# A change to a kernel

A Trainium2 kernel in Tile. Each change is traced through the code before it is run; then its result is given, and at the end why.

## The inputs

From the reference program:

~~~python
D_MODEL = 1024
BATCH = 1
SEQ = 256
DEPTH = 2
FOURIER_WIDTH = D_MODEL // 2
FOURIER_GROUPS = 4
CONV_WIDTH = D_MODEL // 2
CONV_KERNEL = 31
HEAD_DIM = 64
N_Q_HEADS = D_MODEL // HEAD_DIM
N_KV_HEADS = N_Q_HEADS // 4
WINDOW = 128
BLOCK = 128
ROPE_THETA = 10000.0
N_EXPERTS = 16
EXPERT_FF = D_MODEL
CAPACITY_FACTOR = 2
EPS = 1e-6
N_EVEN = (DEPTH + 1) // 2
N_ODD = DEPTH // 2
F32 = jnp.float32
DEPTH_2 = 1
GRID_W = 64
CTX_LEN = 256
N_MIX_GROUPS = 4
D_GROUP = D_MODEL // N_MIX_GROUPS
D_MIX = N_MIX_GROUPS * D_GROUP
A_HEADS = 4
A_QK = 32
A_V = D_GROUP // A_HEADS
Q_BLOCK = 128
ROPE_BASE = 10000.0
B_HEADS = 4
B_DIM = D_GROUP // B_HEADS
WIN_R = 8
WIN_C = 16
POOL_SIZES = (2, 4, 8, 16)
POOL_CH = D_GROUP // len(POOL_SIZES)
HY_CH = D_GROUP
HY_ORDER = 2
HY_SHORT = 3
HY_BANDS = 16
HY_EMB = 1 + 2 * HY_BANDS
HY_HIDDEN = 64
HY_SIN_FREQ = 1.0
HY_MIN_DECAY = math.log(1e-2) / 1.5
HY_MAX_DECAY = math.log(1e-2) / 0.3
N_EXPERT_GROUPS = 4
TOPK_GROUPS = 1
TOP_K = 2
def setup_inputs(seed=0):
    out = dict(first_inputs(seed))
    for name, value in second_inputs(seed + 1).items():
        if name != "x":
            out[name + "_2"] = value
    return out
def setup_inputs(seed=0):
    import zlib
    import numpy as np
    out = dict(_drawn_inputs(seed))
    spreads = {}
    factors = {'mix_norm_g': 8.0,
     'ffn_norm_g': 3.786,
     'conv_b': 3.47,
     'conv_ln_g': 8.0,
     'conv_ln_b': 8.0,
     'attn_sink': 8.0,
     'router_b': 8.0,
     'b_rpb_2': 34.04,
     'a_lambda_2': 3.678,
     'pool_scale_2': 2.865}
    for name, (base, spread) in spreads.items():
        noise = np.random.default_rng([zlib.crc32(name.encode()), seed]).standard_normal(out[name].shape)
        drawn = base * np.exp(spread * noise) if base else spread * noise
        out[name] = jnp.asarray(drawn.astype(out[name].dtype))
    for name, factor in factors.items():
        out[name] = (out[name] * factor).astype(out[name].dtype)
    return out
~~~

## The kernel

This version passes the check below. Parts that the changes do not touch are left out, as marked.

~~~python
import math
from contextlib import ExitStack, contextmanager
import numpy as np
import concourse.bass as bass
import concourse.tile as tile
from concourse import mybir
from concourse._compat import with_exitstack
F32 = mybir.dt.float32
BF16 = mybir.dt.bfloat16
I32 = mybir.dt.int32
U32 = mybir.dt.uint32
AF = mybir.ActivationFunctionType
# ... lines 13 to 15 left out
D = 1024
S = 256
E = 16
# ... lines 19 to 30 left out
        self.at, self.n, self.parts = {}, 0, []
# ... lines 32 to 36 left out
        self.at[name] = (self.n, w)
# ... lines 38 to 120 left out
def tap_pack(i):
# ... lines 122 to 129 left out
    p.add("ts", ks)
# ... lines 131 to 228 left out
        self.tiles = tiles
# ... lines 230 to 234 left out
        self.tiles, self.freed = {}, set()
# ... lines 236 to 259 left out
    live = [list(g) if isinstance(g, tuple) else [g, 1] for g in gens]
# ... lines 261 to 272 left out
def trunk_kernel(ctx: ExitStack, tc: tile.TileContext, I: dict, O: dict):
# ... lines 274 to 276 left out
    ring = ctx.enter_context(tc.tile_pool(name="ring", bufs=RING))
# ... lines 278 to 326 left out
    def experts(l, lo=0, hi=E):
# ... lines 328 to 362 left out
    for e in range(E):
# ... lines 364 to 472 left out
    def fill(n=1):
        while n and fillers:
# ... lines 475 to 478 left out
            except StopIteration:
                fillers.pop(0)
# ... lines 481 to 501 left out
        A.activation(spare, after, AF.Sqrt, scale=0.0)
# ... lines 503 to 560 left out
    def add_gated(acc, gb, b, h, pool, ss, tag, bufs=2):
# ... lines 562 to 637 left out
    def mixer0():
        L0 = l0_consts()
        with tc.tile_pool(name="m0", bufs=1, reuse_waits="tile") as wk, ExitStack() as inner:
# ... lines 641 to 652 left out
            for dst, nm, j in ((kc[:, 0], "tc", 0), (kc[:, 1], "tc", 1), (ks[:, 0], "ts", 0), (ks[:, 1], "ts", 1), (kb, "tb0", 0)):
# ... lines 654 to 696 left out
            wb = inner.enter_context(tc.tile_pool(name="m0b", bufs=1, reuse_waits="tile"))
            Y = [wb.tile([128, 512], F32, name=f"Y{f}") for f in range(4)]
            for j in range(2):
                re, im = U[j], U[2 + j]
                t = wb.tile([128, 512], F32, name="yt", bufs=2)
                V.tensor_tensor(Y[j], re, kc[:, j], op=OP.mult)
                V.tensor_tensor(t, im, ks[:, j], op=OP.mult)
                V.tensor_tensor(Y[j], Y[j], t, op=OP.subtract)
                t = wb.tile([128, 512], F32, name="yt", bufs=2)
                V.tensor_tensor(Y[2 + j], im, kb if j == 0 else kc[:, 1], op=OP.mult)
                V.tensor_tensor(t, re, ks[:, j], op=OP.mult)
                V.tensor_tensor(Y[2 + j], Y[2 + j], t, op=OP.add)
# ... lines 709 to 728 left out
            for b in range(2):
                p = bank()
                T.matmul(p, cv("ones", 0, 1), cb, start=True, stop=False)
                for f in (0, 2, 1, 3):
                    T.matmul(p, inv[:, f, b * 128:(b + 1) * 128], Y[f], start=False, stop=f == 3)
# ... lines 734 to 767 left out
            gb = gate_rows([wb.tile([128, 512], F32, name=f"Y{h}") for h in range(2)], gqs[0, 0])
# ... lines 769 to 812 left out
    def moe_ec(l, ss, side=None, last=None):
        shsc, gq = ada[l, 1], gqs[l, 1]
        with tc.tile_pool(name=f"moe{l}", bufs=1, reuse_waits="tile") as wk:
# ... lines 816 to 848 left out
            afs = [wk.tile([16, S], F32, name="hid", bufs=2) for _ in range(2)]
# ... lines 850 to 861 left out
            bd = wk.tile([128, D], F32, name="Y")[:16, :512].rearrange("p (a b) -> p a b", a=16)
# ... lines 863 to 891 left out
            for g in range(4):
                Y = wk.tile([128, D], F32, name="Y")
                gT = wk.tile([128, S], F32, name="gT")
                V.tensor_scalar(gT, cv("iota_r"), cc[:, 16 + g:17 + g], None, op0=OP.is_equal)
                for j in range(4):
# ... lines 897 to 901 left out
                    if e == E - 1:
                        table_of_roots(sg[0:1, 0:1])
                    pu = proj32(("up", l, e), lambda kt: xg[:, kt, 32 * j:32 * j + 32])
                    hid = wk.tile([128, 256], F32, name="hid", bufs=2)
                    V.tensor_tensor(hid, pu[:, :256], sg, op=OP.mult)
                    pt = bank()
                    for h in range(2):
                        T.transpose(pt[:, h * 128:(h + 1) * 128], hid[:, h * 128:(h + 1) * 128], ident)
# ... lines 910 to 912 left out
                    for q in range(4):
                        V.scalar_tensor_tensor(Y[32 * j:32 * j + 32, q * 256:(q + 1) * 256], pd[32 * q:32 * q + 32, :256],
# ... lines 915 to 923 left out
                for b in range(2):
                    for h in range(2):
                        p = bank()
                        T.matmul(p, gT[:, b * 128:(b + 1) * 128], Y[:, h * 512:(h + 1) * 512], start=True, stop=True)
# ... lines 928 to 961 left out
    def mixer1(ss, rope):
        sn, cs, maskb, idb, nsink = rope
        with tc.tile_pool(name="m1", bufs=1, reuse_waits="tile") as wk:
# ... lines 965 to 1040 left out
            def values(k):
# ... lines 1042 to 1046 left out
                for u in range(2):
                    e = P.pop((k, u))
# ... lines 1049 to 1160 left out
    def mixer2(ss, ss2, spec, hcT, kT, va, bk, bv, lam):
        hkc, hks, hkb = spec["kc"], spec["ks"], spec["kb"]
        with tc.tile_pool(name="m2", bufs=1, reuse_waits="tile") as wk:
# ... lines 1164 to 1240 left out
            def attention_a():
# ... lines 1242 to 1266 left out
                for t in range(4):
                    softmax(scores(*steps[t]), *steps[t])
                    yield
                    attend(po, es.pop(steps[t]), va, *steps[t])
# ... lines 1271 to 1291 left out
            def attention_b():
# ... lines 1293 to 1316 left out
                for t in range(4):
# ... lines 1318 to 1320 left out
                    attend(po, es.pop(steps[t]), bv, *steps[t])
# ... lines 1322 to 1329 left out
            def short(g, j0):
                p = yield from g
                for j in range(2):
                    c = j0 + j
                    ws = vv("hsw")[:, 3 * c:3 * c + 3]
                    A.activation(hs[:, c], p[:, j], AF.Identity, bias=vv("hsb")[:, c:c + 1], scale=ws[:, 1:2])
                    V.scalar_tensor_tensor(hs[:, c, 1:], p[:, j, :255], ws[:, 0:1], hs[:, c, 1:], op0=OP.mult, op1=OP.add)
                    V.scalar_tensor_tensor(hs[:, c, :255], p[:, j, 1:], ws[:, 2:3], hs[:, c, :255], op0=OP.mult, op1=OP.add)
# ... lines 1338 to 1358 left out
            def hyena():
# ... lines 1360 to 1391 left out
                Y = yield from spectrum(tok[:, 0], 0)
# ... lines 1393 to 1395 left out
                for b in range(2):
                    for f in range(4):
                        T.matmul(p[:, b * 256:(b + 1) * 256], inv[:, f, b * 128:(b + 1) * 128], Y[f], start=f == 0, stop=f == 3)
                V.tensor_tensor(tok[:, 1], tok[:, 1], p.rearrange("p (b c) -> p b c", b=2), op=OP.mult)
                yield
                Y = yield from spectrum(tok[:, 1], 1)
                yield
                p = bank()
                for j in range(2):
                    for f in range(4):
                        T.matmul(p[:, j * 256:(j + 1) * 256], Y[f][:, j * 128:(j + 1) * 128], inv[:, f], start=f == 0, stop=f == 3)
# ... lines 1407 to 1437 left out
    def moe2(ss):
        shsc = ada[2, 1]
        with tc.tile_pool(name="moe2", bufs=1, reuse_waits="tile") as wk:
# ... lines 1441 to 1493 left out
            T.matmul(p[:, 32:48], cv("ones"), one[:, 0], start=True, stop=False)
            T.matmul(p[:, 32:48], cv("ones"), one[:, 1], start=False, stop=True)
            V.scalar_tensor_tensor(rank.rearrange("p b e -> p (b e)"), p[:, :32], 1.0, one.rearrange("p b e -> p (b e)"),
                                   op0=OP.add, op1=OP.mult)
            V.tensor_scalar(rank, rank, -1.0, None, op0=OP.add)
            V.tensor_copy(cnt, p[:, 32:48])
            V.tensor_tensor(gates, sc, one, op=OP.mult)
            V.tensor_reduce(den, gates, axis=AX.X, op=OP.add)
            V.reciprocal(den, den)
            V.tensor_tensor(gates, gates, den[:, :, None].to_broadcast([128, 2, 16]), op=OP.mult)
            ssf = small.tile([128, 2, 2], F32, name="ss")
            tail = []
            @contextmanager
            def in_turn():
                with ExitStack() as held:
                    if tail:
                        held.enter_context(tc.issue_after(tail[-1].ins))
                    yield
            def scatter(sT, Y, k):
                for b in range(2):
                    for h in range(2):
                        p = bank()
                        last = T.matmul(p, sT[:k, b * 128:(b + 1) * 128], Y[:k, h * 512:(h + 1) * 512], start=True, stop=True)
                        V.tensor_tensor(x[:, b, h * 512:(h + 1) * 512], x[:, b, h * 512:(h + 1) * 512], p, op=OP.add)
                return last
            def place(name, shape, t):
                n = t.get("own", "")
                return wk.tile(shape, F32, name=name + n, bufs=1 if n else 2)
            def take(cols_, t, w=64):
                m = w * len(cols_)
                oh = t["oh"] = place("oh", [128, 2, 128], {})
                xg = t["xg"] = place("xg", [128, 8, 128], {})
                it = cv("iota_r")[:, :w]
                for b in range(2):
                    for i, (sl, _) in enumerate(cols_):
                        V.tensor_scalar(oh[:, b, w * i:w * i + w], it, sl[:, b:b + 1], None, op0=OP.is_equal)
                for d4 in range(2):
                    p = bank()
                    for j in range(4):
                        dt = 4 * d4 + j
                        for b in range(2):
                            last = T.matmul(p[:, j * 128:j * 128 + m], n[:, b, dt * 128:(dt + 1) * 128], oh[:, b, :m], start=b == 0, stop=b == 1)
                    for j in range(4):
                        dt = 4 * d4 + j
                        if j % 2:
                            A.activation(xg[:, dt, :m], p[:, j * 128:j * 128 + m], AF.Identity,
                                         bias=shsc[:, 0, dt:dt + 1], scale=shsc[:, 1, dt:dt + 1])
                        else:
                            V.tensor_scalar(xg[:, dt, :m], p[:, j * 128:j * 128 + m], shsc[:, 1, dt:dt + 1],
                                            shsc[:, 0, dt:dt + 1], op0=OP.mult, op1=OP.add)
                return last
            def way_back(cols_, t, w=64):
                m = w * len(cols_)
                og, sT = place("ohg", [128, 2, 128], {}), place("sT", [128, S], t)
                t["sT"] = sT
                it = cv("iota_r")[:, :w]
                for b in range(2):
                    for i, (sl, gt) in enumerate(cols_):
                        t["last"] = V.tensor_scalar(og[:, b, w * i:w * i + w], it, sl[:, b:b + 1], gt[:, b:b + 1],
                                            op0=OP.is_equal, op1=OP.mult)
                p = bank()
                for b in range(2):
                    last = T.transpose(p[:m, b * 128:(b + 1) * 128], og[:, b, :m], ident)
                A.copy(sT[:m], p[:m, :256])
                return last
            def mlp(e, t, i, get=None):
                c, xg, last = slice(64 * i, 64 * i + 64), t["xg"], None
                rows = [slice(64 * h, 64 * h + 64) for h in range(2)]
                weights = get or (lambda nm: [st.get(((nm, e), k)) for k in range(2)])
                def up(nm):
                    w = weights(nm)
                    p = bank("u", 3)
                    for kt in range(8):
                        for h in range(2):
                            last = T.matmul(p[rows[h], :256], xg[:, kt, c], w[kt // 4][:, kt % 4, h * 256:(h + 1) * 256], start=kt == 0, stop=kt == 7)
                    if get is None:
                        free((nm, e), 2)
                    return p, last
                pg, last = up("w1")
                sg = wk.tile([128, 256], F32, name="sg", bufs=2)
                A.activation(sg, pg[:, :256], AF.Silu)
                yield last
                pu, last = up("w3")
                hid = wk.tile([128, 256], F32, name="hid", bufs=2)
                V.tensor_tensor(hid, pu[:, :256], sg, op=OP.mult)
                yield last
                pt = bank()
                for j in range(2):
                    last = T.transpose(pt[:, j * 128:(j + 1) * 128], hid[:, j * 128:(j + 1) * 128], ident)
                hidT = wk.tile([128, 2, 128], F32, name="hidT", bufs=2)
                A.copy(hidT, pt[:, :256])
                if e is None:
                    table_of_roots(hidT[0:1, 0, 0:1])
                yield last
                w = weights("w2")
                pd = bank()
                for kt in range(4):
                    for h in range(2):
                        last = T.matmul(pd[rows[h]], hidT[:, kt % 2, rows[kt // 2]], w[kt // 2][:, kt % 2, h * 512:(h + 1) * 512], start=kt == 0, stop=kt == 3)
                if get is None:
                    free(("w2", e), 2)
                gq2 = gqs[2, 1]
                if "Y" not in t:
                    t["Y"] = place("Y", [128, D], t)
                for h in range(2):
                    V.tensor_tensor(t["Y"][c, h * 512:(h + 1) * 512], pd[rows[h]], gq2[rows[h]], op=OP.mult)
                yield last
            keys = wk.tile([128, 3, 16], F32, name="keys")
            top = small.tile([128, 8], F32, name="top")
            at = wk.tile([128, 8], F32, name="jobat")
            jk = wk.tile([128, 8], F32, name="jobk")
            je = wk.tile([128, 8], F32, name="jobe")
            ji = wk.tile([1, 16], I32, name="jobi")
            def job_slots(j):
                rs = small.tile([128, 2, 2], F32, name="jobrs")
                oe = small.tile([128, 16], F32, name="em")
                both_ = wk.tile([128, 2, 2, 16], F32, name="jobsel")
                V.tensor_scalar(oe, cv("iota_r")[:, :16], je[:, j:j + 1], None, op0=OP.is_equal)
                for k, src in enumerate((rank, gates)):
                    V.tensor_tensor(both_[:, k], src, oe[:, None, :].to_broadcast([128, 2, 16]), op=OP.mult)
                    V.tensor_reduce(rs[:, k], both_[:, k], axis=AX.X, op=OP.add)
                V.tensor_scalar(rs[:, 0], rs[:, 0], jk[:, j:j + 1], None, op0=OP.subtract)
                return [(rs[:, 0], rs[:, 1])]
            def job_weights(j):
                e = nc.values_load(ji[0:1, j:j + 1], engines=(mybir.EngineType.SP,), min_val=0, max_val=15,
                                   skip_runtime_bounds_check_because="held between 0 and 15 above")
                def load(nm):
                    t = ring.tile([128, 2 * SLOT], F32, name="w")
                    v = I[f"moe_{nm}_2"].rearrange("e p i k n -> p e (i k n)")
                    nc.sync.dma_start(t, v[:, bass.ds(e, 1)].rearrange("p e n -> p (e n)"))
                    return [w.rearrange("p (a b) -> p a b", a=2 if nm == "w2" else 4) for w in (t[:, :SLOT], t[:, SLOT:])]
# ... lines 1625 to 1631 stand in the diff
                run(mlp(None, t, 0, ws))
                scatter(t["sT"], t["Y"], 64)
            def jobs(j=1):
                if j == JOBS:
                    return
                with tc.If(n_jobs > j):
                    job(j)
                    jobs(j + 1)
            def both_of(e0):
                return [(rank[:, :, e], gates[:, :, e]) for e in (e0, e0 + 1)]
            banks.close()
            pair_ps.append(ctx.enter_context(tc.tile_pool(name="ps2", bufs=5, space=PSUM)))
            ts = {0: {}}
            take(both_of(0), ts[0])
            way_back(both_of(0), ts[0])
            queue_behind.append(ts[0]["last"])
            fill(99)
            for k in range(3):
                V.scalar_tensor_tensor(keys[:, k], cnt, 64.5 + 64 * k, cv("iota_r")[:, 256 - 48 + 16 * k:256 - 32 + 16 * k], op0=OP.is_gt, op1=OP.mult)
            V.max(top, keys.rearrange("p k e -> p (k e)"))
            V.tensor_scalar(at, top, 0.0, None, op0=OP.is_gt)
            V.tensor_reduce(jk[:, 0:1], at, axis=AX.X, op=OP.add)
            V.tensor_copy(ji[:, 8:9], jk[0:1, 0:1])
            V.tensor_scalar(je, top, 224.0, None, op0=OP.is_ge)
            V.scalar_tensor_tensor(jk, top, 240.0, je, op0=OP.is_ge, op1=OP.add)
            V.tensor_scalar(je, top, -208.0, None, op0=OP.add)
            V.scalar_tensor_tensor(je, jk, -16.0, je, op0=OP.mult, op1=OP.add)
            V.tensor_scalar(je, je, 0.0, 15.0, op0=OP.max, op1=OP.min)
            V.tensor_scalar(jk, jk, 64.0, 64.0, op0=OP.mult, op1=OP.add)
            V.tensor_copy(ji[:, 0:8], je[0:1])
            n_jobs = nc.values_load(ji[0:1, 8:9], engines=ENGINES + (mybir.EngineType.SP,), min_val=0, max_val=JOBS,
                                    skip_runtime_bounds_check_because="a count of keys")
            prev = iter(())
            def turn_of(f):
                with in_turn():
                    last = f()
                if last is not None:
                    tail.append(last)
            first_job = job_slots(0)
            for e in range(E + 1):
                cur = mlp(e, ts[e // 2], e % 2) if e < E else mlp(None, ts[E // 2], 0, first_ws)
# ... lines 1673 to 1679 stand in the diff
                        t = ts.pop(e // 2 - 1)
                        turn_of(lambda: scatter(t["sT"], t["Y"], 128))
                    turn_of(lambda: way_back(cs, t2))
                    if e + 2 == E:
# ... lines 1684 to 1695 stand in the diff
                    sums(ssf, b, h, x)
                    (V if b else G).tensor_tensor(n[:, b, hs], x[:, b, hs], fg[:, hs], op=OP.mult)
            r = rstd(ssf)
            for b in range(2):
                for h in range(2):
                    hs = slice(h * 512, (h + 1) * 512)
                    if h:
                        A.activation(n[:, b, hs], n[:, b, hs], AF.Copy, scale=r[:, b:b + 1])
                    else:
                        V.tensor_scalar(n[:, b, hs], n[:, b, hs], r[:, b:b + 1], None, op0=OP.mult)
                    (nc.sync if h else A).dma_start(O["out"].rearrange("o (b p) d -> p (o b) d", p=128)[:, b, hs], n[:, b, hs])
    spec = dict(kc=keep.tile([128, 2, 512], F32, name="hkc"), ks=keep.tile([128, 2, 512], F32, name="hks"),
                kb=keep.tile([128, 512], F32, name="hkb"))
    a10 = ada_first(1, 0)
    ss = mixer0()
    fill_until(lambda: (0, 1) in ada)
    fl = []
    def filter_part(n):
        def f(wk):
            if not fl:
                fl.append(filters(spec))
            for _ in range(n):
                next(fl[0])
        return f
    ss = moe_ec(0, ss, {2: filter_part(1), 3: filter_part(1), 4: filter_part(2), 5: filter_part(1)})
    fillers.extend([part(a10, 4), ada_first(1, 1), ada_second(0)])
    rope = rope_setup()
    ss = mixer1(ss, rope)
    with tc.tile_pool(name="pre2", bufs=1, reuse_waits="tile") as pre:
        hcT = pre.tile([128, 8, S], F32, name="hcT")
        kT = pre.tile([128, 2, 512], F32, name="kT")
        va = pre.tile([128, 4, 256], F32, name="va")
        bk = pre.tile([128, 2, 512], F32, name="bk")
        bv = pre.tile([128, 4, 256], F32, name="bv")
        lam = pre.tile([128, 1], F32, name="lam")
        cx = {}
        def context_norm(wk):
            minus_lambda(lam)
            c = cx[0] = hcT.rearrange("p k s -> p (k s)").rearrange("p (b d) -> p b d", b=2)
            G.dma_start(c, I["ctx_2"].rearrange("o (b p) d -> p (o b) d", p=128))
            scale_rows(c, c, rstd(all_sums(c)))
        def context_turn(wk):
            modulate(hcT, turn(cx[0]), ada["ctx"])
        def context_a(wk):
            run(to(kT[:, :, :256], feat(hcT, "k", 0)))
            run(to(va[:, 0:2], toks(hcT, "k", 256)))
        def context_b(wk):
            run(to(bk[:, :, :256], feat(hcT, 2, 0)))
            run(to(bv[:, 0:2], toks(hcT, 2, 256)))
        ss2 = small.tile([128, 2, 2], F32, name="ss2")
        ss = moe_ec(1, ss, {2: context_norm, 3: context_turn, 13: context_a, 14: context_b}, ss2)
        fillers.append(ada_second(1))
        ss = mixer2(ss, ss2, spec, hcT, kT, va, bk, bv, lam)
    moe2(ss)
def host_arrays(i):
    a = {k: np.ascontiguousarray(i[k]) for k in _BIG}
    a.update(weight_slots(i))
    vp = vec_pack(i)
    a["vec"] = vp.array()
    a["cst"] = main_consts().array()
    a["pos"] = cols(i["positions"][0], 2)
    tp, fw = tap_pack(i), filter_pack(i)
    a["tpc"] = tp.array()
    a["flfw"] = np.stack([filter_consts().array(SLOT), fw.array(SLOT)], 1)[:, :, None]
    a["l0c"] = l0_consts().array()
    a["dft"] = dft_consts().array(SLOT)
    a["pool"] = pool_consts().array(SLOT)
    a["masks"] = window_masks()
    a["wbias"] = window_layout(i["b_rpb_2"][0])
    return a, {"vec_pack": vp, "tp_pack": tp, "fw_pack": fw}
_BIG = ["x", "ada_b", "final_norm_g", "ctx_2", "ada_b_2", "final_g_2"]
def kernel(**inputs):
    import concourse.bacc as _bacc
    from concourse.bass_utils import run_bass_kernel_spmd as _run
    nc = _bacc.Bacc("TRN2", target_bir_lowering=False, num_devices=1)
    arrays, packs = host_arrays({k: np.asarray(v) for k, v in inputs.items()})
    ins, sent = dict(packs), {}
    for name, a in arrays.items():
        sent[f"in_{name}_dram"] = a
        ins[name] = nc.dram_tensor(f"in_{name}_dram", a.shape, mybir.dt.from_np(a.dtype), kind="ExternalInput").ap()
# ... lines 1776 to 1780 left out
~~~

## The check

Each version is built for the chip and then run in the instruction-level simulator with its race detector on. The run must end, and the outputs must be finite and agree with the reference within bounds. A version can fail by a data race, a semaphore race, a deadlock, NaN or inf, wrong values, a read of memory that it has not written, or a refusal by the build. The simulator fills memory that was never written with NaN and refuses most reads of bytes that still belong to an earlier tile. Tile gives a tile its slot at its first write; tiles of one tag take their slots in the order in which the code first writes them, while other ready work may be reordered; a deadlock over slots is found when the kernel is built. The race detector takes semaphore waits and drains, with what follows from them, as order. Queue order serves between TensorE's matmuls and transposes, except in the row-tile case below; on another engine it does not order a compute instruction's write after an earlier compute instruction's read, whatever the distance. It also counts as data races, when nothing orders them, two engines on one PSUM bank and 32-partition quadrant, reads included; two matmuls from different row tiles of one tiling mode into one bank and quadrant; and two Pool instructions in which different Q7 cores both read or both write the same 16 partitions, the cores being counted from each operand's start partition. A wait on an engine's compute instruction covers its earlier compute instructions. Most reads of SBUF or PSUM bytes last written under another tensor's name are refused, padding included.

## Change 1, to the kernel above

~~~diff
--- before.py
+++ after.py
@@ -1625,7 +1625,7 @@
                 ws = {nm: load(nm) for nm in ("w1", "w3", "w2")}
                 return lambda nm: ws[nm]
             def job(j):
-                ws, t = job_weights(j), {}
+                ws, t = job_weights(j), dict(own="j")
                 cs = job_slots(j)
                 take(cs, t)
                 way_back(cs, t)
@@ -1673,7 +1673,7 @@
                 for g in (cur, prev, cur, prev):
                     turn_of(lambda: next(g, None))
                 if e % 2 == 0 and e < E:
-                    t2 = ts[e // 2 + 1] = dict(own="" if e + 2 < E else "z")
+                    t2 = ts[e // 2 + 1] = {}
                     cs = both_of(e + 2) if e + 2 < E else first_job
                     turn_of(lambda: take(cs, t2))
                     if e:
@@ -1684,12 +1684,12 @@
                         first_ws = job_weights(0)
                 prev = cur
             turn_of(lambda: next(prev))
-            t = ts.pop(E // 2 - 1)
-            turn_of(lambda: scatter(t["sT"], t["Y"], 128))
             turn_of(lambda: next(prev))
             jobs()
-            t = ts.pop(E // 2)
-            scatter(t["sT"], t["Y"], 64)
+            tail.clear()
+            for k in (E // 2 - 1, E // 2):
+                t = ts.pop(k)
+                turn_of(lambda: scatter(t["sT"], t["Y"], 64 if k == E // 2 else 128))
             for b in range(2):
                 for h in range(2):
                     hs = slice(h * 512, (h + 1) * 512)
~~~

### Trace

1. The hunks.
- Hunk 1: `job(j)` gets `own="j"`, so its `sT` and `Y` use tags `sTj`, `Yj` with `bufs=1` in pool `moe2`. `oh`, `xg`, `ohg` are placed with `{}` and keep their tags.
- Hunk 2: the first job's tiles (`ts[8]`) leave `sTz`, `Yz` (bufs 1) for the shared tags `sT`, `Y` (bufs 2).
- Hunk 3: the scatter of `ts[7]` moves from before `jobs()` to after it. `tail.clear()` is added. Both final scatters go through `turn_of`, with k = 128 for `ts[7]` and 64 for `ts[8]`.

2. Space. `sTz` [128, 256] fp32 (1 KiB a partition) and `Yz` [128, 1024] fp32 (4 KiB) go; `sTj` and `Yj` of equal size come. Tags `sT` and `Y` stay at two slots. Net growth is 0 bytes.

3. Tag `sT`, two slots, in the loop. `ts[0]` is written before the loop. At even e the order is `take(t2)`, the scatter of `ts[e//2-1]`, then `way_back(cs, t2)`.
- e=0: sT1 is written; live {0,1}.
- e=2: the scatter of `ts[0]` frees sT0, then sT2; live {1,2}.
- e=8: scatter `ts[3]`, then sT5; live {4,5}.
- e=14: scatter `ts[6]`, then sT8, now shared; live {7,8}.
Does sT8 need a third slot? `turn_of(lambda: scatter(t["sT"], t["Y"], 128))` stands before `turn_of(lambda: way_back(cs, t2))`, so sT6 has its last reader issued first. The count never exceeds two.

4. Tag `Y`, two slots. `mlp` yields four times; `t["Y"] = place("Y", ...)` is in the fourth segment. `(cur, prev, cur, prev)` gives each generator two segments as `cur` and two as `prev`. So expert e writes Y during trip e+1.
- Y0: trip 1 (rows 0:64), trip 2 (rows 64:128), scattered at trip 2.
- Y6: trips 13 and 14, scattered at 14.
- Y7: expert 14 in trip 15, expert 15 in trip 16.
- Y8: the second `next(prev)` after the loop, rows 0:64 as i = 0.
At the write of Y8 only Y7 is live, and Y6's readers come earlier. Y8 takes Y6's slot: live {7,8}, two of two.

5. Inside `tc.If(n_jobs > j)`. Y7, Y8, sT7 and sT8 now fill both slots of both shared tags across the whole conditional. Would a job ask for a third and wait on a scatter placed after the block? `place("sT", [128, S], t)` and `place("Y", [128, D], t)` take `n = "j"`, so the tags are `sTj` and `Yj`. Job 1 writes them and `scatter(t["sT"], t["Y"], 64)` reads them before `jobs(j + 1)` is entered, which releases the single slot for job 2. No cycle forms.

6. Other tags in a job. xg8 is last read by `up("w3")` in trip 16; `hid`, `hidT`, `pt`, `pd` of the first job are consumed in the two `next(prev)` calls before `jobs()`. The first job's ring weights are last read by the w2 matmuls there too. Only SBUF tiles Y and sT cross the block; no PSUM bank is held, since `scatter` calls `bank()` at its own start.

7. Written before read. The scatter of `ts[7]` reads `sT[:128]` and `Y[:128]`. `both_of(14)` gives m = 128, and `A.copy(sT[:m], p[:m, :256])` fills all rows; experts 14 and 15 fill Y rows 0:64 and 64:128. The scatter of `ts[8]` reads `[:64]`: `first_job` has one column pair, m = 64, and c = 0:64. The stale rows 64:128 of the reused slots are not read, because `64 if k == E // 2 else 128` picks 64 for k = 8. In jobs, k = 64 matches m = 64 and c = 0:64.

8. Ordering. `tail[-1]` before the block is a matmul traced before the If. `tail.clear()` makes `if tail:` false, so the scatter of `ts[7]` gets no `issue_after` edge across the block. The scatter of `ts[8]` is queued behind the last matmul of `ts[7]`, forward in program order. The removed `turn_of` only dropped an ordering edge ahead of the w2 segment, which now follows the transposes of the same generator. The lambda runs inside `turn_of` at once, so `t` and `k` are current.

9. Values. All scatters do `V.tensor_tensor(x, x, p, op=OP.add)` on the same slices, tracked as read-modify-write on `x`. Jobs read `n`, `rank` and `gates`, never `x` except by adding. The move changes only fp32 summation order. `sums(ssf, b, h, x)` follows both scatters. Each scatter matmul has `start=True, stop=True` into a fresh bank and writes 128 partitions, so written-bits do not matter. The body of `bank()` is left out.

10. Weighing. No fault follows from the printed lines. The riskiest new condition is both slots of `Y` and `sT` being held across `jobs()`; `dict(own="j")` closes it by giving the jobs their own tags. The residual risk is a slot deadlock at build. The version is expected to pass.

Verdict before the run: it passes the check (chance of passing: 84 in 100).

### Result

The version passed the check.

## Why change 1 passed

A near version deadlocked:

~~~text
DeadlockException: Deadlock detected!
Tile w_8858 (needed by I-8854, BassTileConditionalBlock from kernel.py::1637) is waiting for a slot of tag 'w' (without tag= or offset=, a tile's tag is its name) of pool 'ring' (bufs=7); only 1 of that tag's slots is held (by w_8743), but this control-flow block can't start until as many are free as its body uses.
If the tiles on a line above must be live at the same time, raise bufs= for their tag or give some of them another tag.
  line 1778, in kernel: with tile.TileContext(nc) as tc:
~~~

From that version to this one:

~~~diff
--- before.py
+++ after.py
@@ -1575,5 +1575,5 @@
                 yield last
                 pu, last = up("w3")
-                hid = place("hid", [128, 256], t)
+                hid = wk.tile([128, 256], F32, name="hid", bufs=2)
                 V.tensor_tensor(hid, pu[:, :256], sg, op=OP.mult)
                 yield last
@@ -1684,12 +1684,11 @@
                         first_ws = job_weights(0)
                 prev = cur
+            turn_of(lambda: next(prev))
+            turn_of(lambda: next(prev))
             jobs()
             tail.clear()
-            turn_of(lambda: next(prev))
-            t = ts.pop(E // 2 - 1)
-            turn_of(lambda: scatter(t["sT"], t["Y"], 128))
-            turn_of(lambda: next(prev))
-            t = ts.pop(E // 2)
-            turn_of(lambda: scatter(t["sT"], t["Y"], 64))
+            for k in (E // 2 - 1, E // 2):
+                t = ts.pop(k)
+                turn_of(lambda: scatter(t["sT"], t["Y"], 64 if k == E // 2 else 128))
             for b in range(2):
                 for h in range(2):
~~~

The change is most exposed at entry to `tc.If(n_jobs > j)`. As the message puts it, this control-flow block "can't start until as many are free as its body uses", so here the slot held across it counted against the tiles of that tag in the body.

In the near version `jobs()` stood above both `turn_of(lambda: next(prev))` calls. The first job's w2 matmuls are in its fourth segment, run by the second call, so one `w` slot stayed held, likely w2 as w_8743, leaving 6 of 7 in `ring`. Its reader came after the block, which could not start. Each job loads three `w` tiles (w1, w3, w2) and jobs nest; the total depends on `JOBS`, which is not printed.

Here both calls precede `jobs()`, as before the change, so all three `first_ws` tiles are read out before the block. The `hid` line that also differs concerns pool `moe2`, not tag `w` of `ring`.

What the change does hold across the block is two `Y` and two `sT` tiles, both slots of each tag. `dict(own="j")` sends the body to `sTj` and `Yj`, so it needs none of them. Shared tags there would likely deadlock the same way (not run). A build deadlock gives no program. The pass settles nothing about the chip.

The trace in hindsight. Steps 5 and 6 decided it. Step 5 closed the `Y` and `sT` risk with `own="j"`. Step 6 placed the last read of the first job's ring weights before `jobs()`, the point at which the near version broke. One clause of step 6 is false as written: `Y` and `sT` are not the only tiles that cross the block, since `x`, `n`, `rank`, `gates`, `je`, `jk` and `ji` are live across or into it too; the body allocates none of them anew, so the verdict stands. Step 5 reasoned slot by slot and never stated the message's rule that a block needs its body's slots free at entry; step 6 closed that case all the same. Steps 6 and 9 rested on the left-out `bank()`, as step 9 admitted. The result settles step 10's doubt about a slot deadlock at build.

To carry over. When work is moved across a `tc.If` block, list every tile still live at its entry, ring weights included, and check each tag the body allocates for slots that those tiles hold.
